# A change to a kernel

A Trainium2 kernel in raw Bass. Each change is traced through the code before it is run; then its result is given, and at the end why.

## The inputs

From the reference program:

~~~python
D_MODEL = 1024
BATCH = 1
SEQ = 256
DEPTH = 1
DEC_BATCH = 8
DEC_SEQ = 4
PAST_LEN = 2048
PAGE_SIZE = 128
MIX_WIDTH = D_MODEL
GDN_HEADS = 4
GDN_DK = 128
GDN_DV = MIX_WIDTH // 2 // GDN_HEADS
GLA_HEADS = 4
GLA_DK = 64
GLA_DV = (MIX_WIDTH - GDN_HEADS * GDN_DV) // GLA_HEADS
GLA_GATE_RANK = 16
GLA_GATE_NORMALIZER = 16.0
CONV_WIDTH = 4
CHUNK = 64
N_EXPERTS = 32
TOP_K = 4
D_FF = D_MODEL
SWIGLU_LIMIT = 7.0
SWIGLU_ALPHA = 1.702
MOE_BLOCK = 128
RMS_EPS = 1e-6
L2_EPS = 1e-6
GDN_QK_W = GDN_HEADS * GDN_DK
GDN_V_W = GDN_HEADS * GDN_DV
GDN_CONV_CH = 2 * GDN_QK_W + GDN_V_W
GLA_QK_W = GLA_HEADS * GLA_DK
GLA_V_W = GLA_HEADS * GLA_DV
IN_SPLITS = (GDN_CONV_CH, GDN_V_W, GDN_HEADS, GDN_HEADS, GLA_QK_W, GLA_QK_W, GLA_V_W, GLA_V_W, GLA_GATE_RANK)
IN_DIM = sum(IN_SPLITS)
kernel_name = "hymba_gdn_gla_moe_step"
_drawn_inputs = setup_inputs
def setup_inputs(seed: int = 0) -> dict:
    key = jax.random.key(seed)
    ks = jax.random.split(key, 24)
    f32 = jnp.float32
    L, D = DEPTH, D_MODEL
    def nrm(k, shape, scale):
        return jax.random.normal(k, shape, f32) * scale
    dt = jnp.exp(jax.random.uniform(ks[9], (L, GDN_HEADS), f32, np.log(1e-3), np.log(1e-1)))
    return {
        "x_prompt": nrm(ks[0], (BATCH, SEQ, D), 1.0),
        "x_sample": nrm(ks[1], (DEC_BATCH, DEC_SEQ, D), 1.0),
        "state_gdn_conv": nrm(ks[2], (L, DEC_BATCH, CONV_WIDTH - 1, GDN_CONV_CH), 1.0),
        "state_gdn": nrm(ks[3], (L, DEC_BATCH, GDN_HEADS, GDN_DK, GDN_DV), 0.1),
        "state_gla": nrm(ks[4], (L, DEC_BATCH, GLA_HEADS, GLA_DK, GLA_DV), 0.1),
        "rms_mix_w": 1.0 + nrm(ks[5], (L, D), 0.02),
        "w_in": nrm(ks[6], (L, D, IN_DIM), D ** -0.5),
        "conv_w": nrm(ks[7], (L, CONV_WIDTH, GDN_CONV_CH), CONV_WIDTH ** -0.5),
        "gdn_a_log": jnp.log(jax.random.uniform(ks[8], (L, GDN_HEADS), f32, 1.0, 16.0)),
        "gdn_dt_bias": dt + jnp.log(-jnp.expm1(-dt)),
        "gdn_norm_w": 1.0 + nrm(ks[10], (L, GDN_DV), 0.02),
        "gla_gk_w": nrm(ks[11], (L, GLA_GATE_RANK, GLA_QK_W), GLA_GATE_RANK ** -0.5),
        "gla_gk_b": nrm(ks[12], (L, GLA_QK_W), 0.01),
        "gla_norm_w": 1.0 + nrm(ks[13], (L, GLA_DV), 0.02),
        "w_out": nrm(ks[14], (L, MIX_WIDTH, D), MIX_WIDTH ** -0.5),
        "rms_ffn_w": 1.0 + nrm(ks[15], (L, D), 0.02),
        "w_router": nrm(ks[16], (L, D, N_EXPERTS), D ** -0.5),
        "b_router": nrm(ks[17], (L, N_EXPERTS), 0.01),
        "w_up": nrm(ks[18], (L, N_EXPERTS, D, 2 * D_FF), D ** -0.5),
        "b_up": nrm(ks[19], (L, N_EXPERTS, 2 * D_FF), 0.01),
        "w_down": nrm(ks[20], (L, N_EXPERTS, D_FF, D), D_FF ** -0.5),
        "b_down": nrm(ks[21], (L, N_EXPERTS, D), 0.01),
        "rms_final_w": 1.0 + nrm(ks[22], (D,), 0.02),
    }
def setup_inputs(seed=0):
    import zlib
    import numpy as np
    out = dict(_drawn_inputs(seed))
    spreads = {}
    factors = {'gla_gk_b': 8.0,
     'b_up': 8.0,
     'b_down': 8.0,
     'rms_final_w': 22.633,
     'gdn_norm_w': 2.668,
     'b_router': 2.724,
     'gla_norm_w': 2.707}
    for name, (base, spread) in spreads.items():
        noise = np.random.default_rng([zlib.crc32(name.encode()), seed]).standard_normal(out[name].shape)
        drawn = base * np.exp(spread * noise) if base else spread * noise
        out[name] = __import__('jax').numpy.asarray(drawn.astype(out[name].dtype))
    for name, factor in factors.items():
        out[name] = (out[name] * factor).astype(out[name].dtype)
    return out
~~~

## The kernel

This version passes the check below. Parts that the changes do not touch are left out, as marked.

~~~python
from contextlib import ExitStack
import concourse.bass as bass
from concourse import mybir
P = 128
F32 = mybir.dt.float32
I32 = mybir.dt.int32
ALU = mybir.AluOpType
ACT = mybir.ActivationFunctionType
AX_X = mybir.AxisListType.X
D = 1024
KT = D // P
SEQ, NB, NS = 256, 8, 4
SMP = NB * NS
T = SEQ + SMP
NTT = 3
TN = [P, P, SMP]
# ... lines 17 to 31 left out
def program(nc, a, o):
    ctx = ExitStack()
    with ctx:
# ... lines 35 to 38 left out
        bank = [ctx.enter_context(nc.psum_tensor(f"bank{i}", [P, 512], F32)) for i in range(8)]
# ... lines 40 to 84 left out
        qksq = ring[:, S3 + 8 * RAW:S3 + 8 * RAW + D]
# ... lines 86 to 88 left out
        xb = sb("xb", [P, 3 * D])
        xt = cut(xb, 0, 3, D)
# ... lines 91 to 93 left out
        ob = sb("ob", [P, 3 * D])
# ... lines 95 to 97 left out
        ot = cut(ob, 0, 3, D)
        hist = ob[0:27, 0:D]
        xeT = cut(xb, 0, KT, P)
        yr = xb[:, D:2 * D]
        gu = cut(xb, 2 * D, 2, 512)
# ... lines 103 to 109 left out
        G = cut(rowsel, 0, 3, P)
        GG = cut(rowsel, 3 * P, 3, P)
        convf = share(7, P, 4 * T)
        wfin = hTf[:, 1280:1280 + D]
# ... lines 114 to 118 left out
        x2 = cut(qf, 0, 3, D)
        kgm = [[cut(qf, 3 * D, 4, P), cut(qf, 3 * D + 512, 4, P)], [cut(xb, 1152, 4, P), cut(xb, 1664, 4, P)]]
        aTs = [cut(qf, 3 * D, 4, P), cut(qf, 3 * D + 512, 4, P)]
        sg = cut(qf, 4 * D, 512)
# ... lines 123 to 134 left out
        sls = sb("sls", [P, 2, NB, P])
        slp = sb("slp", [P, 2, P])
# ... lines 137 to 139 left out
        S = bTf[:, T:2 * T]
# ... lines 141 to 158 left out
        gp2 = sb("gp2", [P, 3, 2])
        wsm = cut(wsmf, 0, KT, 80)
        wr = cut(wsmf, 0, KT, E_N)
        brt = wsmf[:, KT * E_N:KT * E_N + E_N]
# ... lines 163 to 168 stand in the diff
        hist_rest = share(7, P, QK)
        gt = share(6, P, 3, 68)
        eg = share(6, P, 3, H)
        ekd = share(6, P, 3, H)
# ... lines 173 to 176 left out
        wnorm = sb("wnorm", [P, 2])
        vrow = share(6, 60, P)
        vecT = share(6, P, 60)
# ... lines 180 to 182 left out
        ss = sb("ss", [P, 3])
        rst = sb("rst", [P, 3])
# ... lines 185 to 188 left out
        names = """ld_x ld_vec ld_gate ld_cst ld_sm ld_bias ld_st ld_router w_in1 w_in2
            ident_ok masks_ok v_step ss_ok rst_in rst_ok h_ok p_vec vec_ok p_hT
            hT_ok p_cT cT_ok p_at p_proj proj_ok conv_lin conv_sig conv_ok
            cs_ok p_convt convt_ok p_gk gk_x gk_e gk_l bT_ok gate_x gate_e
            gate_l gb_ok p_gt gt_ok gt_exp p_gi di_ok dexp_ok d_ok ss8_ok
            rs8_ok qkn_ok p_qkT qkT_ok p_MA MA_ok p_y y_ok p_inv inv_ok
# ... lines 195 to 205 stand in the diff
        ST_BANKS = [(6, 7), (0, 4), (3, 2), (0, 4), (7, 2), (4, 3)]
        OUT = [(0, 0, 1), (0, 1, 5), (2, 0, 6), (2, 1, 7), (1, 0, 0), (1, 1, 4)]
        X2 = {(t, j): i + 1 for i, (t, j, b) in enumerate(OUT)}
        LG_BANKS = (1, 5, 6)
# ... lines 210 to 215 left out
        def place(n, odd, first=False):
            return (n - RING if n > RING else (n + 1) % RING) if first else (n + 4 * odd) % RING
        def landed(k, n, odd, first=False):
            return (16 if n < RING - 1 else 32) if first else k * 48 + 16 * ((n + 12 * odd) // RING + 1)
# ... lines 220 to 233 left out
        sems = {n: sem(n) for n in names}
# ... lines 235 to 238 left out
            def tick(self, ins, name):
                ins.then_inc(sems[name], 1)
                self.n[name] = self.n.get(name, 0) + 1
            def done(self, ins, name):
                self.tick(ins, name)
                self.eng.wait_ge(sems[name], self.n[name])
        def wait(eng, name, value):
            if value > 0:
                eng.wait_ge(sems[name], value)
# ... lines 248 to 256 left out
        def _(sp):
            sp.dma_start(xt[:, 0:2, :], a["x_prompt"].rearrange("a (t p) d -> p (a t) d", p=P)).then_inc(sems["ld_x"], 16)
            sp.dma_start(xt[0:SMP, 2, :], a["x_sample"].rearrange("b s d -> (b s) d")).then_inc(sems["ld_x"], 16)
# ... lines 260 to 270 left out
            for u in range(7):
# ... lines 272 to 275 left out
                if u == 1:
# ... lines 277 to 282 left out
                    for h in range(H):
                        r = 64 * (h % 2)
                        sp.dma_start(sls[r:r + 64, h // 2, :, :], a["state_gla"][0, :, h].rearrange("b k v -> k b v")).then_inc(sems["ld_st"], 16)
# ... lines 286 to 302 left out
            def load_unit(p, n, odd, first=False):
# ... lines 304 to 307 left out
                s = place(n, odd, first)
# ... lines 309 to 315 left out
            sp.wait_ge(sems["p_up_s"], 4)
# ... lines 317 to 319 left out
            sp.wait_ge(sems["out_done"], 16 * 2)
# ... lines 321 to 325 left out
            for m in range(8):
                if m == 2:
                    sp.wait_ge(sems["p_lg"], 3)
                if m == 6:
                    sp.wait_ge(sems["p_up_s"], 6)
                sp.dma_start(extra[m], dn[0, 0, :, 512 * m:512 * (m + 1)]).then_inc(sems["ld_w0" if m == 0 else "ld_extra"], 16)
            for n in range(9, 12):
                name, value = used(0, n - 9)
                sp.wait_ge(sems[name], value)
                load_unit(0, n, 0, True)
            for n in range(5):
                name, value = used(0, n + 3)
                sp.wait_ge(sems[name], value)
                load_unit(1, n, 1)
            def refill(p, i, before, odd, n):
                name, value = used(i, n - RING) if n >= RING else used(before, n + 12 - RING)
                sp.wait_ge(sems[name], value)
# ... lines 343 to 352 left out
            for t in range(NTT):
                sp.wait_ge(sems["y_fin"], t + 1)
                dst = o[0][0, P * t:P * (t + 1), :] if t < 2 else o[1].rearrange("b s d -> (b s) d")
                sp.dma_start(dst, x2[0:TN[t], t, :]).then_inc(sems["st_out"], 16)
            sp.wait_ge(sems["st_out"], 48)
        @block.gpsimd
        def _(g):
# ... lines 360 to 365 left out
            c.done(g.tensor_tensor(rst[:], rst[:], mhalf[:, 0:3], ALU.pow), "rst_ok")
# ... lines 367 to 400 left out
            for dst, at in ((o[2][0, 0], slice(0, 3)), (o[5].rearrange("l b r c -> (l b r) c"), slice(3, 27))):
                g.dma_start(dst[:, 0:D], hist[at]).then_inc(sems["hist_out"], 16)
                g.dma_start(dst[:, D:CH], hist_rest[at]).then_inc(sems["hist_out"], 16)
            c.done(g.tensor_tensor(tri[:], upi, ident[:], ALU.subtract), "tri_ok")
            c.done(g.tensor_tensor(twos[:].rearrange("p a b -> p (a b)"), ident[:, 0:2 * E_N], ident[:, 2 * E_N:P], ALU.add), "tri_ok")
            c.done(g.iota(slots_io[:], pattern=[[1, CAP]], base=0, channel_multiplier=0,
                          allow_small_or_imprecise_dtypes=True), "tri_ok")
            def seq_rows(h):
                if h < 4:
                    src = qkv[0:SMP, 2, QK + h * P:QK + (h + 1) * P]
                    c.tick(g.tensor_tensor(kdm[h][0:SMP], bc(src.unsqueeze(1), SMP, NB, P), bc(seqm[:].unsqueeze(2), SMP, NB, P), ALU.mult), "kdm_ok")
                else:
# ... lines 413 to 416 left out
                    c.tick(i, "kdm_ok")
            g.wait_ge(sems["p_smp"], 1)
            for h in range(4):
                c.tick(g.tensor_tensor(sgs[:, :, h, :], sgs[:, :, h, :], bc(egl[:, h, 2:10].unsqueeze(2), P, NB, P), ALU.mult), "dec_ok")
# ... lines 421 to 425 left out
            for h in range(4, 6):
                st = sls[:, h - 4]
                c.tick(g.tensor_tensor(st, st, bc(ebl[:, h - 4, 2:10].unsqueeze(2), P, NB, P), ALU.mult), "dec_ok")
            for t in range(NTT):
# ... lines 430 to 436 left out
            for at, n in ((SMP, 32), (64, 64)):
                c.done(g.memset(ot[at:at + n, 2, :], 0.0), "pad_ok")
            g.wait_ge(sems["hist_out"], 64)
            g.wait_ge(sems["ch_ok"], 5)
            g.dma_start(o[3][0, 0].rearrange("h k v -> k h v"), sgp[:]).then_inc(sems["out_done"], 16)
            g.wait_ge(sems["p_up_s"], 4)
            g.wait_ge(sems["kdm_ok"], 4)
# ... lines 444 to 446 left out
            g.dma_start(o[6][0].rearrange("b h k v -> k (b h) v"), ring[:, 0:UNIT].rearrange("p (a v) -> p a v", v=P)).then_inc(sems["out_done"], 16)
            g.wait_ge(sems["ss2_ok"], 6)
            g.wait_ge(sems["rs2_in"], 1)
            c.done(g.tensor_tensor(rst[:], rst[:], mhalf[:, 0:3], ALU.pow), "rst_ok")
# ... lines 451 to 469 stand in the diff
            def turn(out, src, n):
                return pe.transpose(out, src, ident[0:n, 0:n])
            pe.wait_ge(sems["ident_ok"], 2)
            pe.wait_ge(sems["ld_vec"], 80)
            c.tick(turn(bank[7][:, 0:60], vrow, 60), "p_vec")
            def keep_warm(b, times):
                for _ in range(times):
                    pe.matmul(bank[b][:], ident[:], x2[:, 0, 0:512], start=True, stop=True)
# ... lines 478 to 484 stand in the diff
                for t in range(NTT):
                    i = turn(bank[k % 4][:, TO[t]:TO[t] + TN[t]], xt[0:TN[t], t, k * P:(k + 1) * P], TN[t])
                c.tick(i, "p_hT")
            def g_sums(t):
# ... lines 489 to 495 left out
            def rows_t(t):
                n = TN[t]
                pe.wait_ge(sems["qkn_ok"], 3 * t + 2)
                for j in range(3):
# ... lines 500 to 502 left out
                    for h in range(H):
                        i = turn(bank[4 + at % 4][:, h * n:(h + 1) * n], src[:, h * P:(h + 1) * P], n)
# ... lines 505 to 527 left out
            def conv_rows(u):
                pe.wait_ge(sems["conv_ok"], u + 1)
                for t in range(NTT):
                    at = 3 * u + t
                    wait(pe, "convt_ok", at - 2)
                    for n in range(4):
                        i = turn(bank[4 + at % 3][0:TN[t], n * P:(n + 1) * P],
# ... lines 535 to 538 left out
            pe.wait_ge(sems["v_step"], 1)
# ... lines 540 to 544 left out
            for n in range(12):
                i = turn(bank[4][:, 24 * n:24 * n + 24], crow[0:24, n * P:(n + 1) * P], 24)
# ... lines 547 to 552 left out
            for t in range(NTT):
                i = turn(bank[7][0:TN[t], 68 * t:68 * t + 68], gb[:, TO[t]:TO[t] + TN[t]], 68)
# ... lines 555 to 565 left out
            for t in range(NTT):
# ... lines 567 to 585 left out
            def gla_sample(r, b):
# ... lines 587 to 591 left out
                for j in range(2):
                    at = 64 * r + 32 * j + NS * b
                    i = pe.matmul(bank[1][:, at:at + NS], sls[64 * r:64 * r + 64, j, b, :],
# ... lines 595 to 633 left out
            for at in range(6):
                wait(pe, "rows_ok", at - 1)
                for n in range(4):
                    if at < 3:
                        i = turn(bank[2 + at % 2][0:TN[at], n * P:(n + 1) * P], convT[:, n, TO[at]:TO[at] + TN[at]], P)
                    else:
                        i = turn(bank[2 + at % 2][0:27, n * P:(n + 1) * P], cs[:, 4 * (at - 3) + n, :], P)
                c.tick(i, "p_rows")
            pe.wait_ge(sems["rows_ok"], 5)
            for t in range(NTT):
                n = TN[t]
                pe.wait_ge(sems["MA_ok"], 2 * t + 1)
                for h in range(H):
                    i = turn(bank[INV_BANKS[t][0]][0:n, h * n:(h + 1) * n], NMt[t][:, h, :], n)
# ... lines 648 to 733 left out
            def state_update(h):
                pe.wait_ge(sems["kdm_ok"], h + 1)
# ... lines 736 to 760 left out
            def columns(t, j):
# ... lines 762 to 764 left out
                wait(pe, "xnT_ok", at - 1)
                for k in range(4):
                    i = turn(bank[3 - at % 2][:, k * n:(k + 1) * n], by_cols(x2[0:n, t, 512 * j:512 * (j + 1)])[:, :, k], n)
                c.tick(i, "p_xnT")
            def logits(t, j):
                at = XT.index((t, j))
                if at < 5:
                    pe.wait_ge(sems["xnT_ok"], at + 1)
                else:
                    pe.wait_ge(sems["lgT_ok"], 1)
# ... lines 775 to 777 left out
                if j == 1:
                    c.tick(i, "p_lg")
# ... lines 780 to 782 left out
            for h in range(H):
                i = turn(bank[7][0:SMP, h * P:(h + 1) * P], sqT[:, h % 2, 32 * (h // 2):32 * (h // 2) + 32], P)
# ... lines 785 to 827 left out
            pe.wait_ge(sems["route_ok"], 1)
            pe.wait_ge(sems["tri_ok"], 3)
            sel = lambda t: selm[0:TN[t], E_N * t:E_N * (t + 1)]
            for t in range(NTT):
# ... lines 832 to 834 left out
            for t in range(NTT):
                i = pe.matmul(bank[6][0:32, 0:E_N], ones[0:TN[t], 0:32], sel(t), start=t == 0, stop=t == NTT - 1)
            c.tick(i, "p_pos")
# ... lines 838 to 845 left out
            def gates_t():
                pe.wait_ge(sems["gat_ok"], 1)
                pe.wait_ge(sems["lg_ok"], 5)
                for t in range(NTT):
                    ins = turn(bank[5][0:E_N, TO[t]:TO[t] + TN[t]], gates[0:TN[t], E_N * t:E_N * (t + 1)], TN[t])
# ... lines 851 to 861 left out
            def up(i, q, k, odd, first=False, last_w=None):
# ... lines 863 to 867 left out
                for u in range(4):
                    n = 4 * q + u
                    if first and q == 0 and u == 2:
                        pe.wait_ge(sems["st_ok"], 6)
                        gather(1, 4)
                        gates_t()
                    if first and q == 0 and u == 0:
                        pe.wait_ge(sems["lgT_ok"], 2)
                    elif first and q == 0 and u == 1:
# ... lines 877 to 879 left out
                    s = place(n, odd, first)
                    pe.wait_ge(sems[f"ld_w{s}"], landed(k, n, odd, first))
# ... lines 882 to 891 left out
            def act_t(q, w):
                pe.wait_ge(sems["act_ok"], w)
                for j in range(4):
                    last = turn(bank[5 - q][:, j * P:(j + 1) * P], by_cols(gu[:, 1])[:, :, j], P)
                last.then_inc(sems["p_at"], 1)
            def down(q, u, k, odd, first=False):
                n = 8 + 2 * q + u
                if first and n == 8:
                    pe.wait_ge(sems["ld_extra"], 112)
                    w = [[extra[2 * kk + h] for h in range(2)] for kk in range(4)]
                else:
                    s = place(n, odd, first)
                    pe.wait_ge(sems[f"ld_w{s}"], landed(k, n, odd, first))
# ... lines 905 to 910 left out
                last.then_inc(sems["w_used" if u < 1 else "p_yd"], 1)
            def gather(j, b):
                for n in range(4):
                    for t in range(NTT):
# ... lines 915 to 920 stand in the diff
            gather(0, 5)
            pe.wait_ge(sems["ld_bias"], 64)
            def two_experts(i, w, k, odd, first=False, last=False):
                up(i, 0, k, odd, first, w if last else None)
                if not first:
# ... lines 926 to 928 left out
                up(i, 1, k, odd, first)
                pe.wait_ge(sems["G_ok"], i * 2 + 2)
                for t in range(NTT):
                    ins = turn(bank[4][:, TO[t]:TO[t] + TN[t]], GG[0:TN[t], t, :], TN[t])
                ins.then_inc(sems["p_S"], 1)
                act_t(0, i * 2 + 1)
# ... lines 935 to 941 stand in the diff
                    pe.wait_ge(sems["S_ok"], i + 3)
                    act_t(1, i * 2 + 2)
                    down(0, 1, k, odd, first)
                else:
# ... lines 946 to 954 stand in the diff
            last = pe.value_load(rnd[0:1, 0:1], min_val=PAIRS // 2 - 1, max_val=5 * PAIRS // 2 - 1)
            with pe.Fori(0, last) as m:
                two_experts(m * 2 + 1, m * 2, m, 1)
                two_experts(m * 2 + 2, m * 2 + 1, m + 1, 0)
# ... lines 959 to 964 left out
        def _(v):
# ... lines 966 to 968 left out
            v.memset(ss[:], 1.0)
            v.memset(ss8[:], 1.0)
            v.memset(mhalf[:], -0.5)
            v.memset(gb, 0.0)
            v.memset(resets, 1.0)
            c.done(v.memset(gt, 0.0), "v_step")
# ... lines 975 to 989 stand in the diff
            v.wait_ge(sems["proj_ok"], 1)
            v.wait_ge(sems["ld_gate"], 48)
            c.done(v.tensor_scalar(gtmp[0:4, 0, :], sm[0:4, :], gate2[:, 1:2], None, ALU.add), "v_step")
            c.tick(v.scalar_tensor_tensor(out=gtmp[0:4, 1, :], in0=gtmp[0:4, 0, :], scalar=-1.0, in1=gtmp[0:4, 0, :],
                                          op0=ALU.mult, op1=ALU.max), "gate_x")
            def conv(u):
# ... lines 996 to 1000 left out
                    c.done(v.tensor_copy(samples(raw[:, n, HEAD + SEQ:RAW])[:, :, 0:HEAD], samples(old[:, n, :])), "v_step")
                for i in range(4):
                    for n in range(4):
                        w = vecT[:, 8 + 12 * i + 4 * u + n:9 + 12 * i + 4 * u + n]
                        if i == 0:
                            c.done(v.tensor_scalar(ce[:, n, 0:CW], raw[:, n, 0:CW], w, None, ALU.mult), "v_step")
                        else:
                            tap = v.scalar_tensor_tensor(out=ce[:, n, 0:CW], in0=raw[:, n, i:i + CW], scalar=w,
                                                         in1=ce[:, n, 0:CW], op0=ALU.mult, op1=ALU.add)
# ... lines 1010 to 1015 left out
                c.done(v.tensor_tensor(convT[:, :, 0:SEQ], ce[:, :, 0:SEQ], e[:, :, 0:SEQ], ALU.mult), "v_step")
# ... lines 1017 to 1021 left out
            def rows(u):
                for t in range(NTT):
# ... lines 1024 to 1033 left out
            c.done(v.tensor_scalar(g0, g0, 0.0, None, ALU.max), "v_step")
            c.done(v.tensor_tensor(g0, g0, gtmp[0:4, 1, :], ALU.add), "v_step")
            c.done(v.tensor_scalar(g0, g0, gate2[:, 2:3], -1.0, ALU.mult, ALU.mult), "v_step")
            c.done(v.tensor_tensor_scan(gb[0:4, :], resets[0:4, :], g0, 0.0, ALU.mult, ALU.add), "v_step")
            be = gtmp[32:36, 0, :]
            c.done(v.tensor_scalar(be, be, 1.0, None, ALU.add), "v_step")
# ... lines 1040 to 1051 left out
            for t in range(NTT):
# ... lines 1053 to 1056 left out
            c.done(v.tensor_scalar(ss8[:], ss8[:], EPS, None, ALU.add), "ss8_ok")
            rows(2)
            v.wait_ge(sems["p_gk"], 1)
            for j in range(2):
                c.done(v.tensor_scalar(gE[:, j, :], bank[5 + j][:, 0:T], vecT[:, 56 + j:57 + j], None, ALU.add), "v_step")
# ... lines 1062 to 1064 left out
            c.done(v.tensor_scalar(r8[:, :, 0:4], r8[:, :, 0:4], float(P) ** -0.5, None, ALU.mult), "v_step")
# ... lines 1066 to 1080 left out
            for t in range(NTT):
# ... lines 1082 to 1089 left out
            c.done(v.tensor_tensor(nbeg, gt[:, :, 32:36], eg, ALU.mult), "v_step")
            c.done(v.tensor_scalar(nbeg, nbeg, -1.0, None, ALU.mult), "v_step")
            v.wait_ge(sems["dexp_ok"], 4)
            v.wait_ge(sems["masks_ok"], 48)
            for t in range(NTT):
# ... lines 1095 to 1097 left out
            for t in range(NTT):
# ... lines 1099 to 1106 left out
            for t in range(NTT):
# ... lines 1108 to 1110 left out
                c.done(v.tensor_copy(Tt[t], eye), "v_step")
# ... lines 1112 to 1116 left out
            c.done(v.tensor_scalar(gE, gE, 0.0, None, ALU.min), "v_step")
            c.done(v.tensor_tensor(gE, gE, gQ, ALU.subtract), "v_step")
            c.done(v.tensor_scalar(gE, gE, 1.0 / 16, None, ALU.mult), "v_step")
            for j in range(2):
                c.done(v.tensor_tensor_scan(bT[:, j, :], resets, gE[:, j, :], 0.0, ALU.mult, ALU.add), "bT_ok")
            for t in range(NTT):
# ... lines 1123 to 1135 left out
                c.done(v.tensor_tensor(e4, b4, bc(b4[:, :, :, w - 1:w], P, 2, nb, 2 * w), ALU.subtract), "v_step")
# ... lines 1137 to 1143 left out
            def gather(k):
                v.wait_ge(sems["p_glvl"], k + 1)
                m = mone if k == 0 else mu[:, k - 1, :]
                for r in range(2):
                    dst = AG[:].rearrange("p (q r) i -> p q r i", r=2)[:, :, r, :]
                    i = v.copy_predicated(dst, bc(m.unsqueeze(1), P, 4, P), bank[6 + r][:].rearrange("p (q i) -> p q i", q=4))
                if k < 3:
                    i = v.copy_predicated(AGs[0:SMP], bc(m[0:SMP, 0:SMP].unsqueeze(1), SMP, H, SMP),
                                          bank[1][0:SMP, 0:H * SMP].rearrange("p (q i) -> p q i", q=H))
                c.done(i, "ag_ok")
# ... lines 1154 to 1193 left out
            c.done(v.tensor_tensor(tmp, hd(bank[2][:]), col(nbeg[:, 1, :], P), ALU.mult), "v_step")
# ... lines 1195 to 1197 left out
            c.done(v.tensor_tensor(hd(o1), hd(bank[3][:]), col(eg[:, 1, :], P), ALU.mult), "v_step")
# ... lines 1199 to 1215 left out
            def states(h):
                v.wait_ge(sems["p_up_s"], h + 1)
                v.wait_ge(sems["dec_ok"], h + 1)
# ... lines 1219 to 1237 left out
            c.done(v.tensor_tensor(hd(vn[0:SMP, 2, :]), hd(bank[6][0:SMP, :]), col(nbeg[0:SMP, 2, :], SMP), ALU.mult), "v_step")
# ... lines 1239 to 1242 left out
            c.done(v.tensor_tensor(sgp[:], sgp[:], bc(egl[:, :, 1:2], P, H, P), ALU.mult), "v_step")
# ... lines 1244 to 1259 left out
            c.done(v.tensor_copy(og, bank[7][0:SMP, :]), "v_step")
            c.done(v.tensor_tensor(og, og, bank[0][0:SMP, :], ALU.add), "v_step")
# ... lines 1262 to 1294 left out
            c.tick(v.tensor_copy(hT[:, 4:8, P:SEQ], bank[2][:, 0:4 * P].rearrange("p (k i) -> p k i", k=4)), "lgT_ok")
            v.wait_ge(sems["ss2_ok"], 6)
            halves = ss8[:, 0:6].rearrange("p (t j) -> p t j", j=2)
            c.done(v.scalar_tensor_tensor(out=rst[:], in0=halves[:, :, 0], scalar=EPS, in1=halves[:, :, 1], op0=ALU.add, op1=ALU.add), "rs2_in")
            v.wait_ge(sems["rst_ok"], 2)
            for t in range(NTT):
                n = TN[t]
                v.wait_ge(sems["p_lg"], (1, 3, 2)[t])
                c.done(v.scalar_tensor_tensor(out=lg[0:n, E_N * t:E_N * (t + 1)], in0=bank[LG_BANKS[t]][0:n, 0:E_N],
                                              scalar=rst[0:n, t:t + 1], in1=brt[0:n], op0=ALU.mult, op1=ALU.add), "lg_ok")
            for t in range(NTT):
# ... lines 1306 to 1310 left out
            c.done(v.tensor_tensor(e3(gts), e3(lg), c3(m4), ALU.is_gt), "v_step")
            c.done(v.tensor_tensor(e3(eqs), e3(lg), c3(m4), ALU.is_equal), "v_step")
            c.done(v.tensor_reduce(ndd[:], e3(gts), AX_X, ALU.add), "v_step")
            c.done(v.tensor_scalar(ndd[:], ndd[:], -1.0, float(TOPK), ALU.mult, ALU.add), "v_step")
            c.done(v.tensor_tensor_scan(pre[:], r32[:], eqs[:], 0.0, ALU.mult, ALU.add), "v_step")
            c.done(v.tensor_tensor(e3(pre), e3(pre), c3(ndd[:].unsqueeze(2)), ALU.is_le), "v_step")
            c.done(v.tensor_tensor(eqs[:], eqs[:], pre[:], ALU.mult), "v_step")
            c.done(v.tensor_tensor(selm[:], gts[:], eqs[:], ALU.add), "route_ok")
            c.done(v.memset(posm[:], 0.0), "v_step")
            states(4)
            v.wait_ge(sems["p_pos"], 1)
            for t in range(NTT):
                n = TN[t]
                cols = slice(E_N * t, E_N * (t + 1))
                c.done(v.scalar_tensor_tensor(out=posm[0:n, cols], in0=bank[0][0:n, cols], scalar=1.0, in1=selm[0:n, cols], op0=ALU.add, op1=ALU.mult), "v_step")
            c.done(v.tensor_scalar(posm[:], posm[:], -1.0, None, ALU.add), "v_step")
            def pick_gu(q, e):
                v.tensor_copy(sels[q], bc(twos[:, :, bass.ds(e, 1)], P, 2, CAP)).then_inc(sems["sel_ok"], 1)
            def swiglu(i, q):
# ... lines 1330 to 1332 left out
                v.tensor_scalar(gu[:, 1], bank[2 * q + 1][:], 7.0, -7.0, ALU.min, ALU.max).then_inc(sems["gu_cl"], 1)
                v.wait_ge(sems["gu_ok"], i * 2 + at)
                v.wait_ge(sems["gu_cl"], i * 2 + at)
                v.scalar_tensor_tensor(out=gu[:, 1], in0=gu[:, 1], scalar=1.0, in1=gu[:, 0], op0=ALU.add, op1=ALU.mult).then_inc(sems["ta_ok"], 1)
                v.wait_ge(sems["ta_ok"], i * 2 + at)
# ... lines 1338 to 1340 left out
            def rows_out(i):
                v.wait_ge(sems["p_yd"], i * 2 + 2)
                v.tensor_copy(yr[CAP:2 * CAP, 512:D], bank[4][CAP:2 * CAP, :]).then_inc(sems["yb_ok"], 1)
            def gain(w, ats=range(6), banks=(6, 7, 6, 7, 6, 7)):
                for at in ats:
# ... lines 1346 to 1348 left out
                    v.tensor_tensor(d, d, bank[banks[at]][0:TN[t], :], ALU.add).then_inc(sems["sc_ok"], 1)
# ... lines 1350 to 1352 left out
            def gates_of(p):
                v.tensor_copy(pp[:], pos3[:, :, bass.ds(p * 2, 2)]).then_inc(sems["pp_ok"], 1)
                v.tensor_copy(gp2[:], gat3[:, :, bass.ds(p * 2, 2)]).then_inc(sems["pp_ok"], 1)
                return v.tensor_scalar(pos3[:, :, bass.ds(p * 2, 2)], pos3[:, :, bass.ds(p * 2, 2)], float(CAP), None, ALU.subtract)
            def token_rows(pcount):
                v.wait_ge(sems["pp_ok"], pcount)
                for t in range(NTT):
                    n = TN[t]
                    last = v.tensor_tensor(two(G[0:n, t, :]), bc(slots_io[0:n].unsqueeze(1), n, 2, CAP), bc(pp[0:n, t, :].unsqueeze(2), n, 2, CAP), ALU.is_equal)
                last.then_inc(sems["G_ok"], 1)
            def gate_rows(gcount):
                v.wait_ge(sems["G_ok"], gcount)
                for t in range(NTT):
                    n = TN[t]
                    last = v.tensor_tensor(two(GG[0:n, t, :]), two(G[0:n, t, :]), bc(gp2[0:n, t, :].unsqueeze(2), n, 2, CAP), ALU.mult)
                last.then_inc(sems["G_ok"], 1)
            v.wait_ge(sems["tri_ok"], 3)
            v.tensor_copy(pp[:], pos3[:, :, 0:2]).then_inc(sems["pp_ok"], 1)
            v.tensor_scalar(pos3[:, :, 0:2], pos3[:, :, 0:2], float(CAP), None, ALU.subtract).then_inc(sems["pp_ok"], 1)
            token_rows(2)
            c.done(v.tensor_reduce(cnt[0:1, 0:1], bank[6][0:1, 0:E_N], AX_X, ALU.max), "lg_ok")
# ... lines 1374 to 1376 left out
            v.wait_ge(sems["gexp_ok"], 1)
            c.done(v.tensor_tensor(gates[:], gates[:], selm[:], ALU.mult), "v_step")
            c.done(v.tensor_reduce(den[:], e3(gates), AX_X, ALU.add), "v_step")
            c.done(v.reciprocal(den[:], den[:]), "v_step")
            c.done(v.tensor_tensor(e3(gates), e3(gates), c3(den[:].unsqueeze(2)), ALU.mult), "gat_ok")
            v.tensor_copy(gp2[:], gat3[:, :, 0:2]).then_inc(sems["pp_ok"], 1)
            v.wait_ge(sems["pp_ok"], 3)
# ... lines 1384 to 1387 left out
                c.done(v.tensor_scalar(cgt[0:1, k:k + 1], cnt[0:1, 0:1], float(CAP * (k + 1)), None, ALU.is_gt), "v_step")
            c.done(v.tensor_reduce(cnt[0:1, 1:2], cgt[0:1, :], AX_X, ALU.add), "v_step")
            c.done(v.tensor_scalar(cnt[0:1, 1:2], cnt[0:1, 1:2], 1.0, None, ALU.add), "v_step")
            c.done(v.tensor_scalar(cgt[0:1, 0:1], cnt[0:1, 1:2], float(PAIRS // 2), -1.0, ALU.mult, ALU.add), "v_step")
            c.done(v.tensor_copy(rnd[:], cgt[0:1, 0:1]), "rnd_ok")
            def two_experts(i, w, first=False, last=False):
                if last:
                    v.wait_ge(sems["sc_ok"], w * 6 + 1)
                    for at in range(6):
# ... lines 1397 to 1399 left out
                        v.tensor_tensor(d, d, bank[b][0:TN[t], :], ALU.add).then_inc(sems["sc_ok"], 1)
                if not first:
                    gain(i if last else w)
                swiglu(i, 0)
                if not last:
                    v.wait_ge(sems["p_gat"], i * 2 + 2)
                    gates_of((i + 1) % PAIRS).then_inc(sems["pp_ok"], 1)
# ... lines 1407 to 1413 left out
            two_experts(0, 0, first=True)
# ... lines 1415 to 1420 left out
            def mean_square(t):
                v.wait_ge(sems["ss2_ok"], t + 7)
                c.tick(v.tensor_scalar(rst[:, t:t + 1], ss[:, t:t + 1], 1.0 / D, EPS, ALU.mult, ALU.add), "rs3_in")
# ... lines 1424 to 1429 left out
            for t in range(NTT):
                n = TN[t]
                v.wait_ge(sems["rs3_ok"], t + 1)
                c.tick(v.scalar_tensor_tensor(out=x2[0:n, t, :], in0=x2[0:n, t, :], scalar=rst[0:n, t:t + 1], in1=wfin[0:n], op0=ALU.mult, op1=ALU.mult), "y_fin")
                if t == 0:
                    mean_square(2)
        @block.scalar
        def _(act):
# ... lines 1438 to 1446 stand in the diff
            b = land(0)
            c.done(act.copy(sm[:], b[0:80, 0:T]), "proj_ok")
            act.wait_ge(sems["gate_x"], 1)
            c.done(act.activation(gtmp[0:4, 1, :], gtmp[0:4, 1, :], ACT.Exp, scale=-1.0), "gate_e")
            c.done(act.activation(gtmp[32:36, 0, :], sm[32:36, :], ACT.Exp, scale=-1.0), "gate_e")
            c.done(act.activation(gate2[:, 2:3], gate2[:, 0:1], ACT.Exp), "gate_e")
            c.done(act.activation(gtmp[0:4, 1, :], gtmp[0:4, 1, :], ACT.Ln, bias=1.0), "gate_l")
            for u in range(3):
# ... lines 1455 to 1457 left out
                for n in range(4):
                    at = 1 + 4 * u + n
                    b = land(at)
                    act.copy(raw[:, n, HEAD:HEAD + SEQ], b[:, 0:SEQ])
                    c.tick(act.copy(samples(raw[:, n, HEAD + SEQ:RAW])[:, :, HEAD:], samples(b[:, SEQ:T])), "proj_ok")
                if u == 2:
                    act.wait_ge(sems["convt_ok"], 6)
                    for t in range(NTT):
                        for e in range(8):
                            i = act.activation(qksq[0:TN[t], e * P:(e + 1) * P], qkv[0:TN[t], t, e * P:(e + 1) * P], ACT.Square,
                                               accum_out=ss8[0:TN[t], 8 * t + e:8 * t + e + 1])
# ... lines 1469 to 1480 left out
            c.done(act.activation(gQ, gQ, ACT.Exp, scale=-1.0), "gk_e")
            c.done(act.activation(gQ, gQ, ACT.Ln, bias=1.0), "gk_l")
            def turned(t):
                n = TN[t]
                for j in range(3):
# ... lines 1486 to 1488 left out
                    c.tick(act.copy(dst, bank[4 + at % 4][:, 0:H * n].rearrange("p (h i) -> p h i", h=H)), "qkT_ok")
# ... lines 1490 to 1492 left out
            for n in range(4):
# ... lines 1494 to 1500 left out
                c.tick(act.copy(convT[:, n, :], b[:, 0:T]), "proj_ok")
                if n == 1:
                    for t in range(NTT):
# ... lines 1504 to 1508 left out
            for at in range(6):
                act.wait_ge(sems["p_rows"], at + 1)
                dst = vg[0:TN[at], at, :] if at < 3 else (hist[:, 0:512], hist[:, 512:D], hist_rest[0:27, :])[at - 3]
                n = TN[at] if at < 3 else 27
                c.tick(act.copy(dst, bank[2 + at % 2][0:n, :]), "rows_ok")
            for k, (l, t) in enumerate(INV):
                n = TN[t]
                act.wait_ge(sems["p_y"], k + 1)
                c.tick(act.copy(Yt[t], bank[INV_BANKS[t][0]][0:n, 0:H * n].rearrange("p (h i) -> p h i", h=H)), "y_ok")
                for x in gate_tiles[k]:
# ... lines 1519 to 1521 left out
                    act.copy(zg[:, x, :], b[:, 0:T])
# ... lines 1523 to 1529 left out
                if k == 9:
                    act.wait_ge(sems["p_smp"], 1)
                    c.tick(act.copy(skT.rearrange("p a b -> p (a b)"), bank[1][:, 0:256]), "smk_ok")
                if k == 11:
                    act.wait_ge(sems["p_gs"], 1)
                    c.tick(act.copy(sqT.rearrange("p a b -> p (a b)"), bank[1][:, 0:128]), "gsT_ok")
                if k == 3 + LEVELS:
                    act.wait_ge(sems["g_lvl"], LEVELS)
                    c.tick(act.activation(gE, bT, ACT.Exp), "ebl_ok")
                    act.copy(ebl[:, :, 0:2], bT[:, :, P - 1:SEQ:P])
                    c.done(act.copy(ebl[:, :, 2:10], bT[:, :, SEQ + NS - 1:T:NS]), "gt_exp")
# ... lines 1541 to 1545 left out
            for t in range(NTT):
                n = TN[t]
                at = (0, 256, 0)[t]
                c.tick(act.copy(kdg[0:n, t, :], bank[(4, 4, 7)[t]][0:n, at:at + 256]), "kdg_ok")
            act.wait_ge(sems["hist_out"], 64)
            act.wait_ge(sems["p_o0"], 1)
            c.tick(act.copy(ot[:, 0, 0:QK], bank[5][:]), "og_ok")
            act.wait_ge(sems["p_gag"], 1)
            c.tick(act.copy(ot[:, 0, QK:D], bank[6][:]), "og_ok")
            act.wait_ge(sems["p_gch"], 1)
            c.tick(act.copy(slp[:].rearrange("p j d -> p (j d)"), bank[4][:, 0:256]), "slp_ok")
            act.wait_ge(sems["p_gag"], 2)
            c.tick(act.copy(ot[:, 1, QK:D], bank[7][:]), "og_ok")
            act.wait_ge(sems["og_ok"], 3)
            for t in range(NTT):
# ... lines 1561 to 1566 left out
                for e in range(8):
                    dump = rowsel[0:n, e * P:(e + 1) * P] if e < 6 else bTf[0:n, (e - 6) * P:(e - 5) * P]
                    i = act.activation(dump, ot[0:n, t, e * P:(e + 1) * P], ACT.Square,
                                       accum_out=ss8[0:n, 8 * t + e:8 * t + e + 1])
                c.done(i, "sq_ok")
            def half_square(t, j):
                n = TN[t]
                act.wait_ge(sems["x2_ok"], X2[t, j])
                wait(act, "ss2_ok", X2[t, j] - 1)
                c.tick(act.activation(rowsel[0:n, 0:512], x2[0:n, t, 512 * j:512 * (j + 1)], ACT.Square, scale=1.0 / 32,
                                      accum_out=ss8[0:n, 2 * t + j:2 * t + j + 1]), "ss2_ok")
            def columns(t, j, at):
                n = TN[t]
                act.wait_ge(sems["p_xnT"], at)
                c.tick(act.copy(hT[:, 4 * j:4 * j + 4, TO[t]:TO[t] + n], bank[2 + at % 2][:, 0:4 * n].rearrange("p (k i) -> p k i", k=4)), "xnT_ok")
# ... lines 1582 to 1593 left out
            act.wait_ge(sems["rst_ok"], 2)
            act.wait_ge(sems["p_xnT"], 6)
            for t in range(NTT):
                n = TN[t]
                for j in range(2):
                    i = act.activation(by_rows(ot[0:n, t, 512 * j:512 * (j + 1)]), by_cols(x2[0:n, t, 512 * j:512 * (j + 1)]), ACT.Copy, scale=rst[0:n, t:t + 1])
# ... lines 1600 to 1607 stand in the diff
                last.then_inc(sems["xe_ok"], 1)
            def sigmoid(w):
                act.wait_ge(sems["gu_ok"], w)
                act.activation(sg, gu[:, 0], ACT.Sigmoid, scale=1.702).then_inc(sems["sig_ok"], 1)
            def turned_act(q, w):
                act.wait_ge(sems["p_at"], w)
                act.copy(aTs[q].rearrange("p a b -> p (a b)"), bank[5 - q][:]).then_inc(sems["aT_ok"], 1)
            def rows_out(q, h, w):
                act.wait_ge(sems["p_yd"], w)
                act.copy(yr[CAP * q:CAP * (q + 1), 512 * h:512 * (h + 1)], bank[5 - q][CAP * h:CAP * (h + 1), :]).then_inc(sems["yb_ok"], 1)
            act.wait_ge(sems["p_gat"], 1)
            for n in range(4):
                i = act.activation(xeT[:, n, :], bank[5][:, P * n:P * (n + 1)], ACT.Copy, scale=wff[:, n:n + 1])
# ... lines 1621 to 1627 stand in the diff
                sigmoid(i * 2 + 1)
                act.wait_ge(sems["p_S"], i + 2)
                if not first:
                    act.wait_ge(sems["p_sc"], i * 6 + 6 if last else i * 6)
                act.copy(S, bank[4][:, 0:T]).then_inc(sems["S_ok"], 1)
                turned_act(0, i * 2 + 1)
                sigmoid(i * 2 + 2)
# ... lines 1635 to 1646 stand in the diff
            two_experts(0, first=True)
            with act.Fori(0, last) as m:
                two_experts(m * 2 + 1)
                two_experts(m * 2 + 2)
            two_experts(last * 2 + 1, last=True)
            total = last * 2 + 2
            for t in range(NTT):
                n = TN[t]
                act.wait_ge(sems["sc_ok"], total * 6 + (2 * t + 3))
                c.tick(act.activation(slot[0][0:n, 0:D], x2[0:n, t, :], ACT.Square, accum_out=ss[0:n, t:t + 1]), "ss2_ok")
                act.wait_ge(sems["ss2_ok"], t + 7)
# ... lines 1658 to 1677 left out
~~~

## The check

Each version is built for the chip and then run in the instruction-level simulator with its race detector on. The run must end, and the outputs must be finite and agree with the reference within bounds. A version can fail by a data race, a semaphore race, a deadlock, NaN or inf, wrong values, a read of memory that it has not written, or a refusal by the build. The simulator fills memory that was never written with NaN and refuses most reads of bytes that still belong to an earlier tile. The race detector takes semaphore waits and drains, with what follows from them, as order. Queue order serves between TensorE's matmuls and transposes, except in the row-tile case below; on another engine it does not order a compute instruction's write after an earlier compute instruction's read, whatever the distance. It also counts as data races, when nothing orders them, two engines on one PSUM bank and 32-partition quadrant, reads included; two matmuls from different row tiles of one tiling mode into one bank and quadrant; and two Pool instructions in which different Q7 cores both read or both write the same 16 partitions, the cores being counted from each operand's start partition. A wait on an engine's compute instruction covers its earlier compute instructions. Most reads of SBUF or PSUM bytes last written under another tensor's name are refused, padding included.

## Change 1, to the kernel above

~~~diff
--- before.py
+++ after.py
@@ -163,6 +163,7 @@
         extra = [sgp[:].rearrange("p h v -> p (h v)"), wsmf[:, 288:800], hTf[:, 0:512], hTf[:, 512:1024], hTf[:, 1280:1792], hTf[:, 1792:2304],
                  yr[:, 0:512], yr[:, 512:D]]
         b_dn = sls[:].rearrange("p a b v -> p (a b v)")[0:E_N, 0:D]
+        rows_x = sls[:].rearrange("p a b v -> p (a b v)")[:, D:2 * D]
         sm = sb("sm", [80, T])
         gb = share(6, 68, T)
         gtmp = share(6, 36, 2, T)
@@ -195,11 +196,11 @@
             p_tm p_ch ch_ok vd_ok p_smp g_abs g_exp g_lvl p_glvl p_low ag_ok
             ebl_ok zg_ok smk_ok smr_ok p_gkd kdg_ok p_gch gch_ok p_gs gsT_ok p_o0 p_gag og_ok slp_ok qs_e qs_ok sq_ok qksq_ok
             osq_ok o_ok p_oT oT_ok w_out w_out2 x_again x2_ok ld_down p_xnT
-            xnT_ok p_lgT lgT_ok p_lg route_ok ss2_ok rs2_in xn_ok p_pos kdm_ok dec_ok p_up_s
+            xnT_ok p_xr lgT_ok p_lg route_ok ss2_ok rs2_in xn_ok p_pos kdm_ok dec_ok p_up_s
             st_ok p_rows rows_ok hist_out out_done ld_ffn lg_ok tri_ok rnd_ok G_ok
             p_gat p_up p_yd p_sc p_S w_used gu_ok act_ok
             yb_ok sc_ok xe_ok sel_ok S_ok sig_ok ld_w0 ld_w1 ld_w2 ld_w3
-            ld_w4 ld_w5 ld_w6 ld_w7 ld_extra st_out st_out2 pp_ok pad_ok gexp_ok gu_cl ta_ok
+            ld_w4 ld_w5 ld_w6 ld_w7 ld_extra st_out R_ok pp_ok pad_ok gexp_ok gu_cl ta_ok
             aT_ok rs3_in rs3_ok y_fin gat_ok p_gT""".split()
         RING = 8
         WSLOT = [7, 3, 4, 6, 5, 2, 0, 1]
@@ -451,19 +452,20 @@
             for at, n in ((SMP, 32), (64, 64)):
                 c.done(g.memset(G[at:at + n, 2, :], 0.0), "pad_ok")
             g.wait_ge(sems["gch_ok"], 2)
+            g.wait_ge(sems["out_done"], 16 * 2)
             for r in range(2):
-                g.dma_start(o[4][0, 0].rearrange("(j r) k v -> r k j v", r=2)[r], slp[64 * r:64 * r + 64]).then_inc(sems["st_out2"], 16)
+                g.dma_start(o[4][0, 0].rearrange("(j r) k v -> r k j v", r=2)[r], slp[64 * r:64 * r + 64]).then_inc(sems["out_done"], 16)
             g.wait_ge(sems["st_ok"], 6)
             for h in range(H):
                 r = 64 * (h % 2)
-                g.dma_start(o[7][0, :, h].rearrange("b k v -> k b v"), sls[r:r + 64, h // 2, :, :]).then_inc(sems["st_out2"], 16)
-            g.wait_ge(sems["st_out2"], 16 * 6)
+                g.dma_start(o[7][0, :, h].rearrange("b k v -> k b v"), sls[r:r + 64, h // 2, :, :]).then_inc(sems["out_done"], 16)
+            g.wait_ge(sems["out_done"], 16 * 8)
             g.dma_start(b_dn, a["b_down"][0]).then_inc(sems["ld_down"], 16)
             for t in range(NTT):
                 g.wait_ge(sems["rs3_in"], t + 1)
                 c.done(g.tensor_tensor(rst[:, t:t + 1], rst[:, t:t + 1], mhalf[:, t:t + 1], ALU.pow), "rs3_ok")
             g.wait_ge(sems["hist_out"], 16 * 4)
-            g.wait_ge(sems["out_done"], 16 * 2)
+            g.wait_ge(sems["out_done"], 16 * 8)
         @block.tensor
         def _(pe):
             c = Count(pe)
@@ -478,7 +480,7 @@
             def keep_busy(b, times):
                 for _ in range(times):
                     pe.matmul(bank[b][:, 0:P], ident[:], ident[:], start=True, stop=True)
-            keep_busy(6, 14)
+            keep_busy(6, 11)
             pe.wait_ge(sems["h_ok"], 3)
             for k in range(KT):
                 wait(pe, "hT_ok", k - 3)
@@ -915,6 +917,15 @@
                         at = (4 * j + n) * P
                         last = pe.matmul(bank[b][:, n * P:(n + 1) * P], ot[:, t, at:at + P], G[:, t, :], start=t == 0, stop=t == NTT - 1)
                 last.then_inc(sems["p_gat"], 1)
+            def gather_rows(j, b):
+                for t in range(NTT):
+                    last = pe.matmul(bank[b][:], G[:, t, :], ot[:, t, 512 * j:512 * (j + 1)], start=t == 0, stop=t == NTT - 1)
+                last.then_inc(sems["p_gat"], 1)
+            def rows_turned(j, b, value):
+                pe.wait_ge(sems["R_ok"], value)
+                for n in range(4):
+                    last = turn(bank[b][:, n * P:(n + 1) * P], rows_x[:, (4 * j + n) * P:(4 * j + n + 1) * P], P)
+                last.then_inc(sems["p_xr"], 1)
             pe.wait_ge(sems["G_ok"], 1)
             pe.wait_ge(sems["xn_ok"], 3)
             pe.wait_ge(sems["pad_ok"], 4)
@@ -935,7 +946,8 @@
                 if not last:
                     pe.wait_ge(sems["G_ok"], i * 2 + 3)
                     pe.wait_ge(sems["sc_ok"], i * 6 + 1)
-                    gather(0, 7)
+                    gather_rows(0, 7)
+                    gather_rows(1, 6)
                 pe.wait_ge(sems["aT_ok"], i * 2 + 1)
                 down(0, 0, k, odd, first)
                 if last:
@@ -946,9 +958,11 @@
                     down(0, 1, k, odd, first)
                     pe.wait_ge(sems["S_ok"], i + 3)
                     act_t(1, i * 2 + 2)
-                    gather(1, 6)
+                    rows_turned(0, 7, i * 2 + 1)
                 pe.wait_ge(sems["aT_ok"], i * 2 + 2)
                 down(1, 0, k, odd, first)
+                if not last:
+                    rows_turned(1, 6, i * 2 + 2)
                 down(1, 1, k, odd, first)
             two_experts(0, 0, 0, 0, first=True)
             pe.wait_ge(sems["rnd_ok"], 1)
@@ -975,15 +989,18 @@
             c.done(v.memset(resets[:, 0:SEQ:P], 0.0), "v_step")
             c.done(v.memset(resets[:, SEQ:T:NS], 0.0), "v_step")
             c.done(v.memset(rst[:], 1.0), "rst_in")
+            v.wait_ge(sems["ld_x"], 32)
+            c.done(v.tensor_tensor(ot[:, 1, :], xt[:, 1, :], xt[:, 1, :], ALU.mult), "v_step")
+            c.tick(v.tensor_reduce(ss[:, 1:2], ot[:, 1, :], AX_X, ALU.add), "ss_ok")
+            v.wait_ge(sems["p_vec"], 1)
+            c.done(v.tensor_copy(vecT, bank[7][:, 0:60]), "vec_ok")
+            v.tensor_copy(wnorm[:], bank[7][:, 58:60])
             v.wait_ge(sems["ss_ok"], 3)
             c.done(v.tensor_scalar(rst[:], ss[:], 1.0 / D, EPS, ALU.mult, ALU.add), "rst_in")
             v.wait_ge(sems["rst_ok"], 1)
-            for t in range(NTT):
-                n = TN[t]
-                c.done(v.tensor_scalar(xt[0:n, t, :], xt[0:n, t, :], rst[0:n, t:t + 1], None, ALU.mult), "h_ok")
-            v.wait_ge(sems["p_vec"], 1)
-            c.done(v.tensor_copy(vecT, bank[7][:, 0:60]), "vec_ok")
-            v.tensor_copy(wnorm[:], bank[7][:, 58:60])
+            for t in (0, 2):
+                n = TN[t]
+                c.tick(v.tensor_scalar(xt[0:n, t, :], xt[0:n, t, :], rst[0:n, t:t + 1], None, ALU.mult), "h_ok")
             for k in range(KT):
                 v.wait_ge(sems["p_hT"], k + 1)
                 c.done(v.tensor_scalar(hT[:, k, :], bank[k % 4][:, 0:T], vecT[:, k:k + 1], None, ALU.mult), "hT_ok")
@@ -1438,9 +1455,11 @@
             c = Count(act)
             act.wait_ge(sems["ld_x"], 32)
             act.wait_ge(sems["v_step"], 2)
-            for t in range(NTT):
-                n = TN[t]
-                c.done(act.activation(ot[0:n, t, :], xt[0:n, t, :], ACT.Square, accum_out=ss[0:n, t:t + 1]), "ss_ok")
+            for t in (0, 2):
+                n = TN[t]
+                c.tick(act.activation(ot[0:n, t, :], xt[0:n, t, :], ACT.Square, accum_out=ss[0:n, t:t + 1]), "ss_ok")
+            act.wait_ge(sems["rst_ok"], 1)
+            c.tick(act.activation(xt[:, 1, :], xt[:, 1, :], ACT.Copy, scale=rst[:, 1:2]), "h_ok")
             def land(at):
                 act.wait_ge(sems["p_proj"], at + 1)
                 return bank[at % 4]
@@ -1600,8 +1619,11 @@
                 c.tick(i, "xn_ok")
             act.wait_ge(sems["lg_ok"], 4)
             c.tick(act.activation(gates[:], gates[:], ACT.Exp), "gexp_ok")
-            def rows_in(j, b, value):
+            def rows_kept(j, b, value):
                 act.wait_ge(sems["p_gat"], value)
+                act.copy(rows_x[:, 512 * j:512 * (j + 1)], bank[b][:]).then_inc(sems["R_ok"], 1)
+            def rows_in(j, b, name, value):
+                act.wait_ge(sems[name], value)
                 for n in range(4):
                     k = 4 * j + n
                     last = act.activation(xeT[:, k, :], bank[b][:, P * n:P * (n + 1)], ACT.Copy, scale=wff[:, k:k + 1])
@@ -1621,7 +1643,7 @@
                 if n == 1:
                     i.then_inc(sems["lgT_ok"], 1)
             i.then_inc(sems["xe_ok"], 1)
-            rows_in(1, 4, 2)
+            rows_in(1, 4, "p_gat", 2)
             act.wait_ge(sems["p_gT"], 1)
             act.copy(sm[0:E_N, :], bank[5][0:E_N, 0:T]).then_inc(sems["S_ok"], 2)
             def two_experts(i, first=False, last=False):
@@ -1635,12 +1657,16 @@
                 if last:
                     turned_act(1, i * 2 + 2)
                 else:
-                    rows_in(0, 7, i * 2 + 3)
+                    if first:
+                        act.wait_ge(sems["out_done"], 16 * 8)
+                    rows_kept(0, 7, i * 2 + 3)
+                    rows_kept(1, 6, i * 2 + 4)
                 rows_out(0, 0, i * 2 + 1)
                 rows_out(0, 1, i * 2 + 1)
                 if not last:
                     turned_act(1, i * 2 + 2)
-                    rows_in(1, 6, i * 2 + 4)
+                    rows_in(0, 7, "p_xr", i * 2 + 1)
+                    rows_in(1, 6, "p_xr", i * 2 + 2)
                 rows_out(1, 0, i * 2 + 2)
             act.wait_ge(sems["rnd_ok"], 1)
             last = act.value_load(rnd[0:1, 0:1], min_val=PAIRS // 2 - 1, max_val=5 * PAIRS // 2 - 1)
~~~

### Trace

1. Hunks, in order.
- `rows_x`: new view of `sls`, flat columns 1024 to 2047, 128 partitions.
- Names: `p_xr` and `R_ok` come in, `p_lgT` and `st_out2` go.
- Pool: the six state stores now increment `out_done`, behind a new wait at 32; the last waits are at 128.
- PE start: `keep_busy(6, 14)` becomes 11, bank 6.
- PE: new `gather_rows` (`p_gat`) and `rows_turned` (`R_ok`, `p_xr`). The pair loop uses both on banks 7 and 6.
- Vector start: tile 1 squared into `ot[:, 1, :]` and reduced into `ss[:, 1:2]`; the `vecT`/`wnorm` copies move up; tiles 0 and 2 are scaled with ticks.
- ACT start: Squares for tiles 0 and 2; tile 1 scaled after `rst_ok`.
- ACT loop: `rows_kept`; `rows_in` takes a semaphore name.

2. View and space. `sls` is [128, 2, 8, 128], so 2048 columns. `b_dn` is partitions 0 to 31, columns 0 to 1023, and `rows_x` is columns 1024 to 2047. The two share no byte, so the `ld_down` load cannot meet `rows_x`. No allocation grows. Both views carry the name of `sls`, so the tensor-name rule is met.

3. `out_done` counts. Pool issues the `sgp` store (16) and the `ring` store (32), waits for 32, then issues two `slp` stores (64) and four `sls` stores (128). Can a later store satisfy SP's `sp.wait_ge(sems["out_done"], 16 * 2)` early? The third store is issued only after Pool has seen 32, so both first stores are complete by then. The value 128 needs all eight. The printed code has no remaining `st_out2`; omitted lines cannot be searched.

4. First write of `rows_x`. ACT for i=0 runs `act.wait_ge(sems["out_done"], 16 * 8)` before `rows_kept(0, 7, 3)`. The `sls` stores are themselves issued after `st_ok` 6, so the state updates come first as well. Could this wait close a cycle? Pool needs `gch_ok` 2, `st_ok` 6 and its DMAs. PE itself waits for `st_ok` 6 inside the first `up`, before any `gather_rows`. Nothing Pool needs there is shown to come from ACT's pair loop.

5. Vector start. `v.wait_ge(sems["ld_x"], 32)` covers both x loads. The product has two SBUF inputs that both start at partition 0, so the quadrant hang in the Trainium skill's VectorE page does not arise. Its `c.done` on `v_step` orders the reduce after it. The `ss` memset lies before an earlier `v_step` done, so the reduce into `ss[:, 1:2]` follows it. ACT's `v_step` 2 and PE's `v_step` 1 are met by earlier memsets, and the added increment comes after them.

6. `ss_ok`: ACT ticks twice and Vector once. `v.wait_ge(sems["ss_ok"], 3)` needs all three, so which engine is first does not matter. ACT's two Squares write distinct `ot` tiles and distinct `ss` columns, so dropping the wait between them leaves no overlap.

7. ACT's in-place scale of `xt[:, 1, :]` against Vector's read of it. Vector's product is waited for, then `rst_in` 2 is signalled, Pool's pow follows and raises `rst_ok`, and ACT has `act.wait_ge(sems["rst_ok"], 1)`. The read is before the write. `rst` itself is ordered by the same wait.

8. `h_ok`: two Vector ticks and one ACT tick. PE's `pe.wait_ge(sems["h_ok"], 3)` needs all. Vector's next instruction waits for `p_hT`, which follows from that. The next writes under the name `ot[:, 1]` stand much later, behind the projections.

9. Moved wait on `p_vec`. Could Vector now block before `rst_in` 2 while PE needs something that comes after it? PE produces `p_vec` after `ident_ok` 2 and `ld_vec` 80, ahead of `h_ok`. A cycle would need the identity or the vector loads to be made behind the pow. Lines 360 to 365 and SP's 260 to 270 are left out, so this is not visible; no printed line shows such a dependency. Bank 7 is read by Vector while `keep_busy` writes bank 6, which is a different bank.

10. `gather_rows` operands. `G[:, t, :]` is 128 tokens by 128 slots, and `ot` moves 512 fp32 columns, exactly one PSUM bank. Three matmuls accumulate with start at t=0. Result: slots by columns. `rows_turned` transposes block 4j+n to column n*128 of the bank, which is columns by slots, the same as the old `gather`. `wff[:, k:k+1]` still scales by partition afterwards. Values agree. Padding of tile 2 in `ot` and `G` is covered by `pad_ok` 4.

11. Bank 6 is now written earlier; formerly it was after `S_ok`. Trip i=0: `G_ok` 3 and `sc_ok` 1 precede. Vector's `cnt` read of bank 6 stands before the tokens of pair 1 in its queue, and a wait on an engine's compute instruction covers its earlier compute instructions. Trip i=1: `sc_ok` 7 means the base count of 1 plus six gains on banks 6, 7, 6, 7, 6, 7, all complete. A middle trip i=3 waits for 19, again all gains of earlier pairs. So both banks are free before `gather_rows(0, 7)` and `gather_rows(1, 6)`.

12. Counts on `p_gat`: the start gives 1 and 2. Trip i gives 2i+3 and 2i+4, which `rows_kept` awaits. Vector's `p_gat` i*2+2 still means the previous pair's gathers, so the next `G` overwrite is safe.

13. Reuse of banks. ACT copies bank 7 to `rows_x` (`R_ok` 2i+1) and bank 6 (`R_ok` 2i+2). PE rewrites bank 7 after the first and bank 6 after the second. `p_xr` 2i+1 and 2i+2 release `rows_in`. The next trip's `rows_kept` overwrites `rows_x` after `p_gat` 2i+5, issued on PE after both `rows_turned`, so those reads are covered.

14. `xeT`: `rows_in` waits for `p_xr`, later on PE than `up(i, 1)`, so the old rows have been consumed. `xe_ok` still gains two per trip. The waits inside `up` (lines 863 to 879) are left out.

15. Deadlock in a trip. PE: gathers, `aT_ok` 2i+1, `down(0, ...)`, `act_t(1)`, `R_ok` 2i+1, `aT_ok` 2i+2, `down(1, 0)`, `R_ok` 2i+2, `down(1, 1)`. ACT: `turned_act(0)`, sigmoid, both `rows_kept`, both `rows_out(0, ...)`, `turned_act(1)`, both `rows_in`, `rows_out(1, 0)`. Each ACT wait for a PE step is for one whose own ACT needs lie earlier in ACT's list: `p_yd` 2i+1 after `aT_ok` 2i+1, and `p_xr` 2i+2 after `aT_ok` 2i+2. No cycle. The last trip skips gathers, turns, `rows_kept` and `rows_in` alike on both sides.

16. Weighing. No printed line yields a fault. The riskiest new access is ACT's first write of `rows_x` over state rows being stored; `act.wait_ge(sems["out_done"], 16 * 8)` closes it. The remaining doubt is the moved `p_vec` wait against unseen Pool and SP lines. The forecast is a pass.

Verdict before the run: it passes the check (chance of passing: 85 in 100).

### Result

The version passed the check.

## Why change 1 passed

A near version failed with a data race:

~~~text
RaceCondition: Single-core race (core 0)
WRITE(sls) without proper synchronization with prior op READ(sls) that updates out_done to 112, but this WRITE only waited on out_done >= 32. The prior op is SDMA packets on SWDGE queue 0 (qPoolDynamic) engines 0,1,2,3,4,5,6,7,8,9,10,11,12,13,14,15 (#10 on engine 0).
Prior Instruction I-636 :  PL DMACopy out=[dt.float32@out_7_set+16384:[[128, 64], [32768, 8], [1, 128]]] in=[dt.float32@sls_set+1024:[[2048, 64], [128, 8], [1, 128]]] queue=qPoolDynamic mode=Copy oob_is_err=True cce_op=AluOpType.bypass single_packet=False ant_dge_precooked=False  update:S[out_done]+=16
[cut]
~~~

From that version to this one:

~~~diff
--- before.py
+++ after.py
@@ -1658,4 +1658,6 @@
                     turned_act(1, i * 2 + 2)
                 else:
+                    if first:
+                        act.wait_ge(sems["out_done"], 16 * 8)
                     rows_kept(0, 7, i * 2 + 3)
                     rows_kept(1, 6, i * 2 + 4)
~~~

The place most exposed is ACT's first write of `rows_x`. That view is columns 1024 to 2047 of `sls`, the half with `h // 2` equal to 1, which Pool's last two `sls` stores read: h=2 on partitions 0 to 63, h=3 on 64 to 127. On `out_done` the eight stores run to 16, 32, then 48 and 64 for `slp`, then 80, 96, 112 and 128 for `sls`.

The near version lacked only `act.wait_ge(sems["out_done"], 16 * 8)` under `if first:`. Its message names I-636, a read of `sls+1024` over 64 partitions that updates `out_done` to 112, against a write that had waited only for 32. That fits the h=2 store; the writer is likely the first `rows_kept`. SP's `sp.wait_ge(sems["out_done"], 16 * 2)` is a likely source of the inherited 32.

Deciding rule, from the message and the stated check: a compute write must be ordered after a DMA's earlier read by a wait or drain, or what follows from them, that covers its completion. The Trainium skill's DMA page adds that in-flight DMAs sharing one semaphore can fill each other's counts, so the full total is the sound value. Here 128 is the full total.

Later trips need no further wait: no later store reads `sls`, and the `b_dn` load writes columns 0 to 1023 only.

On a chip. No chip run of this version is shown, and a pass in the simulator leaves that open.

The trace in hindsight. The forecast was right. Steps 3 and 4 decided it: eight stores make 128, and ACT waits for 128 before the first `rows_kept`. The near run confirms that this line is needed.

Step 14 is false in "The waits inside `up` (lines 863 to 879) are left out": only 863 to 867 and 877 to 879 are; the lines between, with the `lgT_ok` and `st_ok` waits, are printed.

Step 9's doubt about the `p_vec` wait rested on left-out lines; the pass shows no deadlock there in the simulator. Step 13 omits ACT's last reads of banks 7 and 6 against the later accumulation there; those waits are not printed, and the pass reports no conflict.

To carry over. When a buffer is reused while DMA stores still read it, match the new view's columns and partitions to each store, and check that the first writer waits for the total that covers all of them, not an earlier count on the same semaphore.
